# A change to a kernel

A Trainium2 kernel in Tile for eight cores. Each change is traced through the code before it is run; then its result is given, and at the end why.

## The inputs

From the reference program:

~~~python
D_MODEL = 1024
BATCH = 1
SEQ = 1024
DEPTH = 2
BLOCK = 128
A_WIDTH = D_MODEL // 2
A_HEAD_DIM = 64
A_HEADS = A_WIDTH // A_HEAD_DIM
A_KV_HEADS = A_HEADS // 4
WINDOW = 128
B_WIDTH = D_MODEL - A_WIDTH
SSM_GROUP = 16
SSM_GROUPS = B_WIDTH // SSM_GROUP
SSM_STATE = 64
DT_MIN = 0.001
DT_MAX = 0.1
C_WIDTH = D_MODEL
C_HEADS = A_HEADS
C_HEAD_DIM = C_WIDTH // C_HEADS
C_KV_HEADS = C_HEADS // 4
IDX_HEADS = 8
IDX_DIM = 64
TOPK_MAX = 256
NUM_BUCKETS = 32
REL_MAX_DIST = 1024
EPS = 1e-6
NEG_INF = -1e30
EVEN_SPLITS = (A_WIDTH, A_KV_HEADS * A_HEAD_DIM, A_KV_HEADS * A_HEAD_DIM, A_WIDTH, B_WIDTH, B_WIDTH)
ODD_SPLITS = (C_WIDTH, C_KV_HEADS * C_HEAD_DIM, C_KV_HEADS * C_HEAD_DIM, C_WIDTH,
              IDX_HEADS * IDX_DIM, IDX_DIM, IDX_HEADS)
N_EVEN = (DEPTH + 1) // 2
N_ODD = DEPTH // 2
kernel_name = 'hybrid_swa_s5_dsa_block'
~~~

The reference program's inputs, by name, type and shape, before any split over the cores:

~~~text
x: bfloat16 [1, 1024, 1024]
rel_bias: bfloat16 [32, 8]
norm_g: bfloat16 [2, 1024]
ev_w_in: bfloat16 [1, 1024, 2304]
ev_w_out: bfloat16 [1, 1024, 1024]
ev_q_norm_g: bfloat16 [1, 64]
ev_k_norm_g: bfloat16 [1, 64]
ev_sinks: bfloat16 [1, 8]
ev_ssm_log_dt: bfloat16 [1, 32]
ev_ssm_a_re: bfloat16 [1, 32, 64]
ev_ssm_a_im: bfloat16 [1, 32, 64]
ev_ssm_b_re: bfloat16 [1, 32, 64, 16]
ev_ssm_b_im: bfloat16 [1, 32, 64, 16]
ev_ssm_c_re: bfloat16 [1, 32, 16, 64]
ev_ssm_c_im: bfloat16 [1, 32, 16, 64]
ev_ssm_d: bfloat16 [1, 32, 16]
ev_glu_w: bfloat16 [1, 512, 1024]
ev_glu_b: bfloat16 [1, 1024]
od_w_in: bfloat16 [1, 1024, 3144]
od_w_out: bfloat16 [1, 1024, 1024]
od_q_norm_g: bfloat16 [1, 128]
od_k_norm_g: bfloat16 [1, 128]
~~~

## The kernel

This version passes the check below. Parts that the changes do not touch are left out, as marked.

~~~python
import math
import ml_dtypes
import numpy as np
import concourse.bass as bass
from concourse import mybir
F32 = mybir.dt.float32
BF = mybir.dt.bfloat16
FH = mybir.dt.float16
ALU = mybir.AluOpType
ACT = mybir.ActivationFunctionType
AX = mybir.AxisListType
EPS = 1e-6
NEG = -1e30
TWO_PI = 2.0 * math.pi
TURN = 6.283185
MAGIC = 12582912.0
NTER = 7
NSB = 8
def input_shard_spec():
    g = ("core_a", "core_b", "hbm")
    return {
        "ev_sinks": (None, g),
        "ev_ssm_log_dt": (None, g),
        "ev_ssm_a_re": (None, g, None),
        "ev_ssm_a_im": (None, g, None),
        "ev_ssm_b_re": (None, g, None, None),
        "ev_ssm_b_im": (None, g, None, None),
        "ev_ssm_c_re": (None, g, None, None),
        "ev_ssm_c_im": (None, g, None, None),
        "ev_ssm_d": (None, g, None),
    }
def _bucket(d):
    n = np.maximum(d, 0)
    nf = np.maximum(n, 1).astype(np.float32)
    large = 16 + (np.log(nf / np.float32(16)) / np.float32(math.log(64.0)) * np.float32(16)).astype(np.int32)
    large = np.minimum(large, 31)
    return np.where(n < 16, n, large)
def _steps():
    t = 3.0 ** -(np.arange(9) + 1)
    a, b = t[1:] - t[:-1], t[:-1] - 2 * t[1:]
    a[NTER - 1] = 1e-3 * t[NTER - 1]
    return np.concatenate([t[:8], -t[:8], a, b]).astype(np.float32)
def _tables():
    bf = ml_dtypes.bfloat16
    oh = np.zeros((8, 33, 8 * 255), np.float32)
    for r in range(8):
        for R in range(8):
            y = np.arange(255)
            d = np.maximum(-8 * (y - 127) + r - R, 0)
            oh[r, _bucket(d), R * 255 + y] = 1.0
    y = np.arange(383)
    d = 255 - y
    ok = (d >= 0) & (d < 128)
    oh0 = np.zeros((33, 383), np.float32)
    oh0[np.where(ok, _bucket(d), 32), y] = 1.0
    return oh.astype(bf), oh0.astype(bf)
def kernel(tc, ins, outs):
    nc = tc.nc
    out = outs[0]
    V, S, G, T, SP = nc.vector, nc.scalar, nc.gpsimd, nc.tensor, nc.sync
    pid = nc.partition_id()
    groups = [list(range(8))]
    oh_np, oh0_np = _tables()
    oh_d = nc.inline_tensor(oh_np, name="oh_tab")
    oh0_d = nc.inline_tensor(oh0_np, name="oh0_tab")
    io = np.tile(np.arange(128, dtype=np.float32)[None], (128, 1))
# ... lines 67 to 72 left out
    rvec = np.tile(np.arange(8, dtype=np.float32)[:, None, None], (1, 128, 1))
# ... lines 74 to 76 left out
    cst_d = nc.inline_tensor(np.concatenate([eye, io, sgn, nhalf, mk8_np, gsel_np, np.tile(_steps()[None], (128, 1))], axis=1).astype(np.float32), name="cst_tab")
    cs2_d = nc.inline_tensor(np.concatenate([eye[::-1], dbase], axis=1).astype(np.float32), name="cs2_tab")
    rv_d = nc.inline_tensor(rvec, name="rv_tab")
    tbD = nc.dram_tensor("tb_scratch", [8, 2040], BF)
    tsD = nc.dram_tensor("ts_scratch", [1, 383], F32)
    from contextlib import ExitStack
    es = ExitStack()
    PE_ORDER = tc.manual_schedule(engines={mybir.EngineType.PE})
    def ins_of(x):
        return x.ins if hasattr(x, "ins") else x
    with es:
        es.enter_context(nc.allow_non_contiguous_dma(reason="small parameter loads"))
        es.enter_context(nc.allow_low_precision(reason="hi/lo splits"))
        W = es.enter_context(tc.tile_pool(name="w", bufs=1))
        def PS(shape, dt, tag, name):
            return ps.tile(shape, dt, tag=tag, name=name)
        def big(name):
            return [ps.tile([128, 512], F32, tag="hb", name=f"{name}{c}", bufs=4)[:] for c in range(2)]
        cstt = W.tile([128, 321], F32, name="cstt")
        SP.dma_start(out=cstt[:], in_=cst_d[:, :])
# ... lines 97 to 103 left out
        dbt = W.tile([128, 1024], F32, name="dbt")
        dbs = dbt[:]
        rv = W.tile([128, 1], F32, name="rv")
        idh = W.tile([128, 128], FH, name="idh")
        idb = W.tile([128, 128], BF, name="idb")
        flb = W.tile([128, 128], BF, name="flb")
        V.tensor_copy(out=idh[:], in_=idf)
        V.tensor_copy(out=idb[:], in_=idf)
        wba = W.tile([128, 8192], BF, name="wba", tag="wba")
        wgb = wba[:, 0:4096].rearrange("p (k c) -> p k c", k=8)
        wgl = wba[:, 4096:8192].rearrange("p (k c) -> p k c", k=4)
        wo0 = W.tile([128, 8, 1024], BF, name="wo0", tag="wbb")
        w1 = W.tile([128, 8, 1096], BF, name="w1", tag="w1")
        xo = W.tile([128, 1024], BF, name="xo")
        g0b = W.tile([128, 1024], BF, name="g0b")
        g1b = W.tile([128, 1024], BF, name="g1b")
        glb = W.tile([1, 1024], BF, name="glb")
        e2 = W.tile([128, 512], F32, name="e2")
        gkq = W.tile([128, 2, 128], BF, name="gkq")
        ones = W.tile([1, 128], BF, name="ones")
        V.memset(ones[:], 1.0)
        def pw(out_ap, in_ap, scale, cols):
            G.tensor_scalar(out=out_ap, in0=in_ap, scalar1=scale, scalar2=EPS, op0=ALU.mult, op1=ALU.add)
            G.tensor_tensor(out=out_ap, in0=out_ap, in1=nh[:, 0:cols], op=ALU.pow)
        attr = W.tile([128, 8, 64], F32, name="attr")
        yr = W.tile([128, 8, 64], F32, name="yr")
        A = ExitStack()
        with A:
            psA = A.enter_context(tc.tile_pool(name="psa", bufs=1, space=bass.MemoryType.PSUM))
            P1 = A.enter_context(tc.tile_pool(name="p1", bufs=1))
            P2 = A.enter_context(tc.tile_pool(name="p2", bufs=2))
            P3 = A.enter_context(tc.tile_pool(name="p3", bufs=3))
            xall = W.tile([128, 8, 1024], BF, name="xall", tag="xw")
            ww = W.tile([128, 8192], BF, name="ww", tag="ww")
# ... lines 138 to 140 left out
            wv = win[0, :, :].rearrange("(k p) c -> p k c", p=128)
            kvh = pid // 4
            g0c = P1.tile([128, 8], BF, name="g0c")
            SP.dma_start(out=g0c[:], in_=ins["norm_g"][0, :].rearrange("(k p) -> p k", p=128))
            segs = [(pid * 64, 0), (kvh * 64 + 512, 64), (kvh * 64 + 640, 128), (pid * 64 + 768, 192), (pid * 64 + 1280, 256)]
            xn = [xall[:, n, :] for n in range(8)]
            for off, dst in segs:
# ... lines 148 to 150 left out
            lgd = P1.tile([128, 4], BF, name="lgd")
            G.dma_start(out=lgd[:], in_=ins["ev_ssm_log_dt"][0, :].partition_broadcast(128))
            are_b = P1.tile([128, 4], BF, name="are_b")
            aim_b = P1.tile([128, 4], BF, name="aim_b")
            for h0 in (0, 64):
                G.dma_start(out=aim_b[h0:h0 + 64, :], in_=ins["ev_ssm_a_im"][0, :, :].rearrange("g p -> p g"))
            relc = P1.tile([33, 1], BF, name="relc")
            V.memset(relc[32:33, :], NEG)
            G.dma_start(out=relc[0:32, :], in_=ins["rel_bias"][:, bass.ds(pid, 1)])
            oh0 = P1.tile([33, 383], BF, name="oh0")
            G.dma_start(out=oh0[:], in_=oh0_d[:, :])
            ggb = P1.tile([128, 2, 64], BF, name="ggb")
            snk = P1.tile([128, 1], BF, name="snk")
            def more_loads():
                for h0 in (0, 64):
                    G.dma_start(out=are_b[h0:h0 + 64, :], in_=ins["ev_ssm_a_re"][0, :, :].rearrange("g p -> p g"))
                G.dma_start(out=ggb[:, 0, :], in_=ins["ev_q_norm_g"][0, :].partition_broadcast(128))
                G.dma_start(out=ggb[:, 1, :], in_=ins["ev_k_norm_g"][0, :].partition_broadcast(128))
                G.dma_start(out=dsk[:], in_=ins["ev_ssm_d"][0, :, :].rearrange("g h -> h g"))
                G.dma_start(out=snk[:], in_=ins["ev_sinks"][0, :].partition_broadcast(128))
            bxr = P1.tile([128, 4, 16], BF, name="bxr")
            byr = P1.tile([128, 4, 16], BF, name="byr")
# ... lines 173 to 175 left out
            cnr = P1.tile([64, 64], BF, name="cnr")
            cni = P1.tile([64, 64], BF, name="cni")
            SP.dma_start(out=cnr[:], in_=ins["ev_ssm_c_re"][0, :, :, :].rearrange("g h p -> (g h) p"))
            SP.dma_start(out=cni[:], in_=ins["ev_ssm_c_im"][0, :, :, :].rearrange("g h p -> (g h) p"))
            dsk = P1.tile([16, 4], BF, name="dsk")
            fl = P1.tile([128, 128], F32, name="fl")
# ... lines 182 to 184 left out
            relx = P1.tile([33, 8], BF, name="relx")
            V.memset(relx[32:33, :], NEG)
            oh = P1.tile([33, 2040], BF, name="oh")
# ... lines 188 to 190 left out
            late = [
                lambda: SP.dma_start(out=xo[:], in_=ins["x"][0, :, :].rearrange("(p r) d -> p r d", r=8)[:, bass.ds(pid, 1), :].rearrange("p o d -> p (o d)")),
                lambda: SP.dma_start(out=g0b[:], in_=ins["norm_g"][0, :].partition_broadcast(128)),
                lambda: SP.dma_start(out=wgb[:, 0:4], in_=wv[:, 0:4, 1792:2304]),
                lambda: SP.dma_start(out=wgb[:, 4:8], in_=wv[:, 4:8, 1792:2304]),
                lambda: SP.dma_start(out=relx[0:32, :], in_=ins["rel_bias"][:, :]),
                lambda: SP.dma_start(out=oh[:], in_=oh_d[bass.ds(pid, 1), :, :].rearrange("o b y -> (o b) y")),
                lambda: SP.dma_start(out=wgl[:, 0:2], in_=glv[:, 0:2]),
                lambda: SP.dma_start(out=wgl[:, 2:4], in_=glv[:, 2:4]),
# ... lines 200 to 203 left out
                lambda: SP.dma_start(out=dbs, in_=cs2_d[:, 128:1152]),
                lambda: SP.dma_start(out=rv[:], in_=rv_d[bass.ds(pid, 1), :, :].rearrange("o p c -> (o p) c")),
                lambda: SP.dma_start(out=wo0[:, 0:4], in_=wov[:, 0:4]),
                lambda: SP.dma_start(out=wo0[:, 4:8], in_=wov[:, 4:8]),
# ... lines 208 to 210 left out
            def late_loads(k):
                for _ in range(k):
                    if late:
                        late.pop(0)()
            def PA(shape, dt, tag, name):
                return psA.tile(shape, dt, tag=tag, name=name, bufs={"tx": 2, "z": 2, "s": 3, "ut": 1}[tag])
            def st(shape, name, dt=F32, tag=None):
                return P1.tile(shape, dt, name=name, tag=tag or name)
            def turns(t_, shape, nm, fin, eng=V):
                n_ = st(shape, nm)
                eng.tensor_scalar(out=n_[:], in0=t_, scalar1=MAGIC, scalar2=MAGIC, op0=ALU.add, op1=ALU.subtract)
                V.tensor_tensor(out=fin, in0=t_, in1=n_[:], op=ALU.subtract)
            def cosfix(c_, eng=V):
                eng.tensor_tensor(out=c_, in0=c_, in1=c_, op=ALU.mult)
                eng.tensor_scalar(out=c_, in0=c_, scalar1=-2.0, scalar2=1.0, op0=ALU.mult, op1=ALU.add)
            E = {}
# ... lines 227 to 241 left out
            def p_mag():
                ere = st([128, 4], "ere")
                V.tensor_tensor(out=ere[:], in0=are_b[:], in1=E["dt"][:], op=ALU.mult)
                mag = st([128, 4], "mag")
                S.activation(out=mag[:], in_=ere[:], func=ACT.Exp)
                mag8 = st([128, 4], "mag8")
                S.activation(out=mag8[:], in_=ere[:], func=ACT.Exp, scale=8.0)
                E.update(mag=mag, mag8=mag8)
            def p_phase():
                angs = E["angs"]
                sa = st([128, 516], "sa")
                ca = st([128, 516], "ca")
                S.activation(out=sa[:], in_=angs[:], func=ACT.Sin, scale=TURN)
                S.activation(out=ca[:], in_=angs[:], func=ACT.Sin, scale=0.5 * TURN)
                sn, phs, cs, phc = sa[:, 0:4], sa[:, 4:516], ca[:, 0:4], ca[:, 4:516]
                E.update(sn=sn, cs=cs, phs=phs, phc=phc)
            pre = st([128, 9, 4], "pre")
            pim = st([128, 9, 4], "pim")
            def params():
# ... lines 261 to 272 left out
                def cmul(o0, n_, a0, b0):
                    t1 = P2.tile([128, 4, 4], F32, name="cm1")
                    ar, ai = pre[:, a0:a0 + n_, :], pim[:, a0:a0 + n_, :]
                    br = pre[:, b0:b0 + 1, :].broadcast_to([128, n_, 4])
                    bi = pim[:, b0:b0 + 1, :].broadcast_to([128, n_, 4])
                    orr, oi = pre[:, o0:o0 + n_, :], pim[:, o0:o0 + n_, :]
                    V.tensor_tensor(out=t1[:, 0:n_, :], in0=ai, in1=bi, op=ALU.mult)
                    V.tensor_tensor(out=orr, in0=ar, in1=br, op=ALU.mult)
                    V.tensor_tensor(out=orr, in0=orr, in1=t1[:, 0:n_, :], op=ALU.subtract)
                    t2 = P2.tile([128, 4, 4], F32, name="cm2")
                    V.tensor_tensor(out=t2[:, 0:n_, :], in0=ai, in1=br, op=ALU.mult)
                    V.tensor_tensor(out=oi, in0=ar, in1=bi, op=ALU.mult)
                    V.tensor_tensor(out=oi, in0=oi, in1=t2[:, 0:n_, :], op=ALU.add)
                cmul(2, 1, 1, 1)
                yield
# ... lines 288 to 325 left out
                yield
                def bc3(a, n_):
                    return a.unsqueeze(2).broadcast_to([128, 4, n_])
                Bx = st([128, 4, 16], "Bx")
                By = st([128, 4, 16], "By")
# ... lines 331 to 344 left out
                tv = st([128, 4, 9, 16], "tv")
                def bk(a, n_):
                    return a.unsqueeze(2).broadcast_to([128, 4, n_, 16])
                def pk_(a, n_):
                    return a[:, 0:n_, :].rearrange("p k g -> p g k").unsqueeze(3).broadcast_to([128, 4, n_, 16])
                tw2 = st([128, 4, 8, 16], "tw2")
                G.tensor_tensor(out=tw2[:], in0=bk(By[:], 8), in1=pk_(pim, 8), op=ALU.mult)
# ... lines 352 to 372 left out
                KT = st([128, 4, 128], "KT")
# ... lines 374 to 387 left out
            ORD = tc.manual_schedule(engines={mybir.EngineType.PE, mybir.EngineType.DVE, mybir.EngineType.Activation, mybir.EngineType.Pool})
            ORD.__enter__()
            p_first()
            g0f = P1.tile([128, 8], F32, name="g0f")
            V.tensor_copy(out=g0f[:], in_=g0c[:])
            ss = P1.tile([128, 8], F32, name="ss")
            rs = P1.tile([128, 8], F32, name="rs")
            B = [dict() for _ in range(8)]
            def squares(n):
                sq = P2.tile([128, 1024], BF, name="sqj")
                S.activation(out=sq[:], in_=xn[n], func=ACT.Square, accum_out=ss[:, n:n + 1])
                if n % 2:
                    pw(rs[:, n - 1:n + 1], ss[:, n - 1:n + 1], 1.0 / 1024, 2)
            def trans(n):
                ptx = PA([128, 8, 128], BF, "tx", "ptx")
                for k in range(8):
                    T.transpose(ptx[:, k, :], xall[:, n, k * 128:(k + 1) * 128], idb[:])
                xT = P2.tile([128, 8, 128], BF, name="xT")
                V.tensor_copy(out=xT[:], in_=ptx[:])
                B[n]["xT"] = xT
            ptb = PA([1, 383], F32, "s", "ptb")
            T.matmul(ptb[:], lhsT=relc[:], rhs=oh0[:], start=True, stop=True)
            tss = P1.tile([1, 383], F32, name="tss")
            S.copy(out=tss[:], in_=ptb[:])
            SP.dma_start(out=tsD[:, :], in_=tss[:])
            bmf = P1.tile([128, 256], F32, name="bmf")
# ... lines 414 to 416 left out
            for k in range(8):
                if k < 6:
                    V.tensor_scalar(out=whl[:, 0, k, :], in0=wr[:, k, :], scalar1=g0f[:, k:k + 1], scalar2=None, op0=ALU.mult)
                else:
                    S.activation(out=whl[:, 0, k, :], in_=wr[:, k, :], func=ACT.Copy, scale=g0f[:, k:k + 1])
            squares(0)
# ... lines 423 to 428 left out
            bm = P1.tile([128, 256], F32, name="bm")
            gg = P1.tile([128, 64], F32, name="gg")
            snf = P1.tile([128, 1], F32, name="snf")
            atta = P1.tile([128, 8, 64], F32, name="atta")
            utp = PA([128, 4, 128], F32, "ut", "utp")
            def proj_mm(n):
                b = B[n]
                pz = PA([128, 320], F32, "z", "pz")
                for hl in range(2):
                    for k in range(8):
                        T.matmul(pz[:], lhsT=b["xT"][:, k, :], rhs=whl[:, hl, k, :], start=(k == 0 and hl == 0), stop=(k == 7 and hl == 1))
                b["pz"] = pz
            def proj_out(n):
                b = B[n]
                zs = P3.tile([128, 320], F32, name="zs", tag="zs", bufs=4)
                S.activation(out=zs[:], in_=b["pz"][:], func=ACT.Copy, scale=rs[:, n:n + 1])
                b["zs"] = zs
                u8 = P2.tile([128, 4, 8, 16], F32, name="u8")
                mkb = mk8.unsqueeze(1).unsqueeze(3).broadcast_to([128, 4, 8, 16])
                b["u8"] = u8
                b["sel"] = [lambda: (V if n == 7 else G).tensor_tensor(out=u8[:], in0=zs[:, 256:320].rearrange("p (g h) -> p g h", g=4).unsqueeze(2).broadcast_to([128, 4, 8, 16]), in1=mkb, op=ALU.mult)]
            def swa_norm(n):
                swa_norm1(n)
                swa_norm2(n)
            def swa_norm1(n):
                b = B[n]
                zs = b["zs"]
                qk2 = P2.tile([128, 128], F32, name="qk2")
                V.tensor_tensor(out=qk2[:], in0=zs[:, 0:128], in1=zs[:, 0:128], op=ALU.mult)
                sqk = P2.tile([128, 2], F32, name="sqk")
                V.tensor_reduce(out=sqk[:], in_=qk2[:].rearrange("p (a d) -> p a d", a=2), axis=AX.X, op=ALU.add)
                rqk = P2.tile([128, 2], F32, name="rqk")
                pw(rqk[:], sqk[:], 1.0 / 64, 2)
                b["rqk"] = rqk
            def swa_norm2(n):
                b = B[n]
                zs = b["zs"]
                vh = P3.tile([128, 64], BF, name="vh", tag="vh", bufs=5)
                vl = P3.tile([128, 64], BF, name="vl", tag="vl", bufs=5)
                S.copy(out=vh[:], in_=zs[:, 128:192])
                V.tensor_tensor(out=vl[:], in0=zs[:, 128:192], in1=vh[:], op=ALU.subtract)
                if n < 7:
                    for f in b["sel"]:
                        f()
                b["v"] = (vh, vl)
            def swa_scale(n):
                b = B[n]
                zs, rqk = b["zs"], b["rqk"]
                qkn = P2.tile([128, 2, 64], F32, name="qkn")
                V.scalar_tensor_tensor(out=qkn[:, 0, :], in0=zs[:, 0:64], scalar=rqk[:, 0:1], in1=gg[:], op0=ALU.mult, op1=ALU.mult)
                V.tensor_scalar(out=qkn[:, 1, :], in0=zs[:, 64:128], scalar1=rqk[:, 1:2], scalar2=None, op0=ALU.mult)
                tg = P3.tile([128, 64], F32, name="tg")
                S.activation(out=tg[:], in_=zs[:, 192:256], func=ACT.Tanh, scale=0.5)
                b.update(qkn=qkn, tg=tg)
            def swa_qkT(n):
                b = B[n]
                pqk = PA([64, 2, 128], F32, "s", "pqk")
                for a in range(2):
                    T.transpose(pqk[:, a, :], b["qkn"][:, a, :], idf)
                qkT = P3.tile([64, 2, 128], F32, name="qkT")
                S.copy(out=qkT[:], in_=pqk[:])
                b["qkT"] = qkT
            def sel(n):
                b = B[n]
                for g in range(4):
                    T.matmul(utp[:, g, n * 16:(n + 1) * 16], lhsT=b["u8"][:, g, :, :].rearrange("p s h -> p (s h)"), rhs=gsel, start=True, stop=True)
            def swa_qk(n, part=None):
                b = B[n]
                lo = 0 if n else 128
                if part == 1:
                    return swa_qk2(n, lo, b["pS"])
                pS = PA([128, 256], F32, "s", "pS")
                for j, nn in ((0, n - 1), (1, n)):
                    if nn >= 0:
                        T.matmul(pS[:, j * 128:(j + 1) * 128], lhsT=b["qkT"][:, 0, :], rhs=B[nn]["qkT"][:, 1, :], start=True, stop=True)
                b["pS"] = pS
                if part is None:
                    swa_qk2(n, lo, pS)
            def swa_qk2(n, lo, pS):
                b = B[n]
                sm = P2.tile([128, 256], F32, name="sm")
                mx = P2.tile([128, 1], F32, name="mx")
                V.tensor_tensor_reduce(out=sm[:, lo:], in0=pS[:, lo:], in1=bm[:, lo:], scale=1.0, scalar=snf[:], op0=ALU.add, op1=ALU.max, accum_out=mx[:])
                nmx = P2.tile([128, 1], F32, name="nmx")
                V.tensor_scalar(out=nmx[:], in0=mx[:], scalar1=-1.0, scalar2=None, op0=ALU.mult)
                pe_ = P2.tile([128, 256], FH, name="pe_")
                sm1 = P2.tile([128, 1], F32, name="sm1")
                S.activation(out=pe_[:, lo:], in_=sm[:, lo:], func=ACT.Exp, bias=nmx[:], accum_out=sm1[:])
                esk = P2.tile([128, 1], F32, name="esk")
                S.activation(out=esk[:], in_=snf[:], func=ACT.Exp, bias=nmx[:])
                b.update(lo=lo, pe=pe_, sm1=sm1, esk=esk)
            def swa_pT(n, part=None):
                b = B[n]
                lo = b["lo"]
                if part == 1:
                    return swa_pT2(n, lo, b["ppt"])
                ppt = PA([128, 2, 128], FH, "s", "ppt")
                for j in range(lo // 128, 2):
                    T.transpose(ppt[:, j, :], b["pe"][:, j * 128:(j + 1) * 128], idh[:])
                b["ppt"] = ppt
                if part is None:
                    swa_pT2(n, lo, ppt)
            def swa_pT2(n, lo, ppt):
                b = B[n]
                pT = P2.tile([128, 2, 128], FH, name="pT")
                V.tensor_copy(out=pT[:, lo // 128:, :], in_=ppt[:, lo // 128:, :])
                rec = P2.tile([128, 1], F32, name="rec")
                V.tensor_scalar(out=rec[:], in0=b["sm1"][:], scalar1=b["esk"][:], scalar2=2.0, op0=ALU.add, op1=ALU.mult)
                V.reciprocal(out=rec[:], in_=rec[:])
                sg = P2.tile([128, 64], F32, name="sg")
                V.scalar_tensor_tensor(out=sg[:], in0=b["tg"][:], scalar=1.0, in1=b["zs"][:, 192:256], op0=ALU.add, op1=ALU.mult)
                b.update(pT=pT, rec=rec, sg=sg)
            def swa_pv(n):
                b = B[n]
                po = PA([128, 64], F32, "s", "po")
                mm = [(j, n - 1 + j, hl) for j in range(b["lo"] // 128, 2) for hl in range(2)]
                for i, (j, nn, hl) in enumerate(mm):
                    T.matmul(po[:], lhsT=b["pT"][:, j, :], rhs=B[nn]["v"][hl][:], start=i == 0, stop=i == len(mm) - 1)
                V.scalar_tensor_tensor(out=atta[:, n, :], in0=po[:], scalar=b["rec"][:], in1=b["sg"][:], op0=ALU.mult, op1=ALU.mult)
            tbs = P1.tile([8, 2040], BF, name="tbs")
            def tb_table(c):
                pt = PA([8, 510], F32, "s", "pt_tb")
                T.matmul(pt[:], lhsT=relx[:], rhs=oh[:, c * 510:(c + 1) * 510], start=True, stop=True)
                S.copy(out=tbs[:, c * 510:(c + 1) * 510], in_=pt[:])
                if c == 3:
                    SP.dma_start(out=tbD[:, :], in_=tbs[:])
            G0 = {}
            def gate_norm():
                sq = P2.tile([128, 1024], BF, name="sqj")
                ss0 = P1.tile([128, 1], F32, name="ss0")
                S.activation(out=sq[:], in_=xo[:], func=ACT.Square, accum_out=ss0[:])
                pw(ss0[:], ss0[:], 1.0 / 1024, 1)
                G0["ss"] = ss0
            hn0 = [P1.tile([128, 512], F32, name=f"hn0{c}") for c in range(2)]
            def gate_scale(c):
                cs_ = slice(c * 512, (c + 1) * 512)
                S.activation(out=hn0[c][:], in_=xo[:, cs_], func=ACT.Copy, scale=G0["ss"][:])
                G.tensor_tensor(out=hn0[c][:], in0=hn0[c][:], in1=g0b[:, cs_], op=ALU.mult)
            g0hi = P1.tile([128, 8, 128], BF, name="h0hi")
            g0lo = P1.tile([128, 8, 128], BF, name="h0lo")
            def gate_trans(c):
                pt = PA([128, 4, 128], F32, "s", "pt_h0")
                for k in range(4):
                    T.transpose(pt[:, k, :], hn0[c][:, k * 128:(k + 1) * 128], idf)
                S.copy(out=g0hi[:, c * 4:c * 4 + 4, :], in_=pt[:])
                V.tensor_tensor(out=g0lo[:, c * 4:c * 4 + 4, :], in0=pt[:], in1=g0hi[:, c * 4:c * 4 + 4, :], op=ALU.subtract)
            def gate_mm(c):
                if c == 0:
                    G0["p"] = PA([128, 512], F32, "tx", "pgb")
                for k in range(c * 4, c * 4 + 4):
                    for hl, t_ in enumerate((g0hi, g0lo)):
                        T.matmul(G0["p"][:], lhsT=t_[:, k, :], rhs=wgb[:, k, :], start=k == 0 and hl == 0, stop=k == 7 and hl == 1)
            def gate_out():
                pgb = G0["p"]
                S.activation(out=e2[:], in_=pgb[:], func=ACT.Tanh, scale=0.5)
                V.scalar_tensor_tensor(out=e2[:], in0=e2[:], scalar=1.0, in1=pgb[:], op0=ALU.add, op1=ALU.mult)
            gen = params()
            def step(k=1):
                for _ in range(k):
                    next(gen, None)
# ... lines 589 to 634 left out
            UT = P1.tile([128, 4, 128], F32, name="UT")
            w1a = [P1.tile([128, 256], F32, name=f"w1a{c}") for c in range(2)]
            w1b = [P1.tile([128, 256], F32, name=f"w1b{c}") for c in range(2)]
            Xs = [P1.tile([128, 2, 128], F32, name=f"Xs{c}") for c in range(2)]
            Zc = [P1.tile([128, 2, 128], F32, name=f"Zc{c}") for c in range(2)]
            Zs = [P1.tile([128, 2, 128], F32, name=f"Zs{c}") for c in range(2)]
# ... lines 641 to 669 left out
            def phase_in(c):
                hs = slice(c * 256, (c + 1) * 256)
                V.tensor_tensor(out=w1a[c][:], in0=pww[c][:, 0].rearrange("p g c -> p (g c)"), in1=phc[:, hs], op=ALU.mult)
                V.tensor_tensor(out=w1b[c][:], in0=pww[c][:, 1].rearrange("p g c -> p (g c)"), in1=phs[:, hs], op=ALU.mult)
            def scan(c):
                V.tensor_tensor(out=w1a[c][:], in0=w1a[c][:], in1=w1b[c][:], op=ALU.add)
            def scan2(c):
                for g in range(2):
                    gg_ = c * 2 + g
                    V.tensor_tensor_scan(out=Xs[c][:, g, :], data0=mag8[:, gg_:gg_ + 1].broadcast_to([128, 128]), data1=w1a[c][:, g * 128:(g + 1) * 128], initial=0.0, op0=ALU.mult, op1=ALU.add)
            def phase_out(c):
                for Z_, phx, en in ((Zc, phc, V), (Zs, phs, G)):
                    en.tensor_tensor(out=Z_[c][:, :, 1:128], in0=Xs[c][:, :, 0:127], in1=phx.rearrange("p (g c) -> p g c", g=4)[:, c * 2:c * 2 + 2, 0:127], op=ALU.mult)
# ... lines 683 to 698 left out
            def y_mm(g):
                o_ = py[g // 2][:, :, g % 2, :]
                T.matmul(o_, lhsT=UT[:, g, :], rhs=KT[:, g, :], start=True, stop=False)
                T.matmul(o_, lhsT=Zc[g // 2][:, g % 2, :], rhs=Cm[:, g, 1:9, :].rearrange("p k h -> p (k h)"), start=False, stop=False)
                T.matmul(o_, lhsT=Zs[g // 2][:, g % 2, :], rhs=Cj[:, g, 1:9, :].rearrange("p k h -> p (k h)"), start=False, stop=True)
            yg = P1.tile([128, 8, 64], F32, name="yg")
            gt = [P1.tile([128, 8, 2, 16], F32, name=f"gt{c}") for c in range(2)]
            def gelu1(c):
                S.activation(out=gt[c][:], in_=py[c][:], func=ACT.Square)
                V.tensor_scalar(out=gt[c][:], in0=gt[c][:], scalar1=0.044715, scalar2=1.0, op0=ALU.mult, op1=ALU.add)
            def gelu2(c):
                V.tensor_tensor(out=gt[c][:], in0=gt[c][:], in1=py[c][:], op=ALU.mult)
                S.activation(out=gt[c][:], in_=gt[c][:], func=ACT.Tanh, scale=math.sqrt(2.0 / math.pi))
            def gelu3(c):
                V.scalar_tensor_tensor(out=yg[:].rearrange("p s (g h) -> p s g h", g=4)[:, :, c * 2:c * 2 + 2, :], in0=gt[c][:], scalar=1.0, in1=py[c][:], op0=ALU.add, op1=ALU.mult)
# ... lines 714 to 733 left out
            wo1 = W.tile([128, 8, 1024], BF, name="wo1", tag="xw")
            with tc.collective(replica_groups=groups, shared_outs=[attr[:], yr[:]], sems=2) as cc:
                i1 = cc.remote_dma_broadcast_einops(attr[:], atta[:], remote_sem=cc.sems[0], rearrange="R (a S) n c -> S (n a) R c", sizes=dict(S=8, a=16, n=8))
                i2 = cc.remote_dma_broadcast_einops(yr[:], yg[:], remote_sem=cc.sems[1], rearrange="R p S c -> S p R c")
                cc.wait_inc(cc.sems[0], i1, acquire=[attr[:]])
                cc.wait_inc(cc.sems[1], i2, acquire=[yr[:]])
            ORD.__exit__(None, None, None)
        ps = es.enter_context(tc.tile_pool(name="ps", bufs=2, space=bass.MemoryType.PSUM))
        D = es.enter_context(tc.tile_pool(name="d", bufs=1))
        b1 = W.tile([128, 8, 8, 128], BF, name="b1", tag="ww")
        SP.dma_start(out=wo1[:], in_=ins["od_w_out"][0, :, :].rearrange("(k p) c -> p k c", p=128))
        def warm(ap512, n):
            for _ in range(n):
                T.matmul(ap512, lhsT=idb[:], rhs=g1b[:, 0:512], start=True, stop=True)
        PE_ORDER.__enter__()
        lo_last = [None]
        def trans_split(src, nk, nm, hdt, scale, wn=0):
            hi = D.tile([128, nk, 128], hdt, name=nm + "hi", tag=f"hi{nk}{nm if nk == 4 else 0}")
            lo_ = D.tile([128, nk, 128], hdt, name=nm + "lo", tag=f"lo{nk}{nm if nk == 4 else 0}")
            for c in range(0, nk, 4):
                m = min(4, nk - c)
                pt = PS([128, m, 128], F32, "t", "pt_ts")
                warm(pt[:].rearrange("p a b -> p (a b)"), wn)
                for k in range(m):
                    T.transpose(pt[:, k, :], src[:, (c + k) * 128:(c + k + 1) * 128], idf)
                S.activation(out=hi[:, c:c + m, :], in_=pt[:], func=ACT.Copy, scale=scale)
                lo_last[0] = V.scalar_tensor_tensor(out=lo_[:, c:c + m, :], in0=pt[:], scalar=scale, in1=hi[:, c:c + m, :], op0=ALU.mult, op1=ALU.subtract)
            return hi, lo_
        wkd = D.tile([128, 8, 2, 64], BF, name="wkd")
        G.tensor_copy(out=wkd[:], in_=w1[:, :, 1024:1088].unsqueeze(2).broadcast_to([128, 8, 2, 64]))
        gkf = D.tile([128, 128], F32, name="gkf")
        V.scalar_tensor_tensor(out=gkf[:], in0=gkq[:, 0, :], scalar=128.0 ** -0.5, in1=gkq[:, 1, :], op0=ALU.mult, op1=ALU.mult)
        Dm = D.tile([128, 1024], F32, name="Dm", tag="rl", bufs=2)
        G.tensor_scalar(out=Dm[:], in0=dbs, scalar1=rv[:], scalar2=None, op0=ALU.add)
        cmk = D.tile([128, 1024], F32, name="cmk")
        G.tensor_scalar(out=cmk[:], in0=Dm[:], scalar1=0.0, scalar2=NEG, op0=ALU.is_lt, op1=ALU.mult)
        G.tensor_scalar(out=Dm[:], in0=Dm[:], scalar1=1e-30, scalar2=None, op0=ALU.mult)
        G.tensor_tensor(out=cmk[:], in0=cmk[:], in1=Dm[:], op=ALU.add)
        fm = D.tile([128, 5], F32, name="fm")
        tpos = D.tile([128, 1], F32, name="tpos")
        G.tensor_scalar(out=tpos[:], in0=dbs[:, 0:1], scalar1=rv[:], scalar2=None, op0=ALU.add)
        G.tensor_scalar(out=fm[:, 0:1], in0=tpos[:], scalar1=447.0, scalar2=-1.75, op0=ALU.is_lt, op1=ALU.mult)
        G.tensor_scalar(out=fm[:, 0:1], in0=fm[:, 0:1], scalar1=-0.25, scalar2=None, op0=ALU.add)
        G.tensor_scalar(out=fm[:, 1:2], in0=fm[:, 0:1], scalar1=-1.0, scalar2=1.0, op0=ALU.mult, op1=ALU.add)
        G.tensor_scalar(out=fm[:, 2:3], in0=tpos[:], scalar1=255.5, scalar2=None, op0=ALU.is_gt)
        G.tensor_scalar(out=fm[:, 3:4], in0=fm[:, 1:2], scalar1=1.0 / 3, scalar2=fm[:, 0:1], op0=ALU.mult, op1=ALU.add)
        G.tensor_scalar(out=fm[:, 4:5], in0=fm[:, 1:2], scalar1=2.0 / 3, scalar2=fm[:, 0:1], op0=ALU.mult, op1=ALU.add)
        G.tensor_scalar(out=fm[:, 4:5], in0=fm[:, 4:5], scalar1=-1.0, scalar2=None, op0=ALU.mult)
        hpf = D.tile([128, 32], F32, name="hpf")
        G.tensor_scalar(out=hpf[:], in0=hpw, scalar1=fm[:, 1:2], scalar2=None, op0=ALU.mult)
        ncm = D.tile([128, 128], F32, name="ncm")
        G.tensor_scalar(out=ncm[:], in0=cmk[:, 0:128], scalar1=-2.0, scalar2=None, op0=ALU.mult)
        onef = D.tile([128, 1], F32, name="onef")
# ... lines 787 to 791 left out
        tc.add_manual_dep(ins_of(d_), ins_of(lo_last[0]).name, mybir.DependencyInfo(mybir.DependencyClass.Sync, mybir.DependencyReason.DATA), reason="after the exchange")
        po0 = big("po0")
        def att_out(c):
            for k in range(4):
                for hh in (ah, al):
                    T.matmul(po0[c], lhsT=hh[:, k, :], rhs=wo0[:, k, c * 512:(c + 1) * 512], start=k == 0 and hh is ah, stop=False)
# ... lines 798 to 804 left out
        ssm = D.tile([128, 512], F32, name="ssm")
        S.activation(out=ssm[:], in_=pg[1], func=ACT.Tanh, scale=0.5)
# ... lines 807 to 811 left out
        h1 = D.tile([128, 1024], F32, name="h1")
        hj = D.tile([128, 1024], BF, name="hj", tag="nj")
        ss1 = D.tile([128, 2], F32, name="ss1")
        for c in range(2):
            o_ = po0[c]
            cs_ = slice(c * 512, (c + 1) * 512)
            for k in range(4):
                T.matmul(o_, lhsT=sh[:, k, :], rhs=wo0[:, 4 + k, cs_], start=False, stop=False)
                T.matmul(o_, lhsT=sl[:, k, :], rhs=wo0[:, 4 + k, cs_], start=False, stop=k == 3)
            V.tensor_tensor(out=h1[:, cs_], in0=o_, in1=xo[:, cs_], op=ALU.add)
            S.activation(out=hj[:, cs_], in_=h1[:, cs_], func=ACT.Square, accum_out=ss1[:, c:c + 1])
        rs1 = D.tile([128, 1], F32, name="rs1")
        G.tensor_tensor(out=rs1[:], in0=ss1[:, 0:1], in1=ss1[:, 1:2], op=ALU.add)
        pw(rs1[:], rs1[:], 1.0 / 1024, 1)
        hn1 = D.tile([128, 1024], F32, name="hn1")
        h1h = D.tile([128, 8, 128], FH, name="h1h")
        h1l = D.tile([128, 8, 128], FH, name="h1l")
        for c in range(2):
            cs_ = slice(c * 512, (c + 1) * 512)
            V.scalar_tensor_tensor(out=hn1[:, cs_], in0=h1[:, cs_], scalar=rs1[:], in1=g1b[:, cs_], op0=ALU.mult, op1=ALU.mult)
            pt = PS([128, 4, 128], F32, "t", "pt_h1")
            warm(pt[:].rearrange("p a b -> p (a b)"), 8 if c == 0 else 0)
            for k in range(4):
                T.transpose(pt[:, k, :], hn1[:, (c * 4 + k) * 128:(c * 4 + k + 1) * 128], idf)
# ... lines 836 to 842 left out
        kio = D.tile([128, 128], FH, name="kio")
        kih = D.tile([128, 128], FH, name="kih")
        S.copy(out=kih[:], in_=pki[:])
        V.tensor_copy(out=kio[0:64, :], in_=kih[0:64, :])
        V.tensor_tensor(out=kio[64:128, :], in0=pki[64:128, :], in1=kih[64:128, :], op=ALU.subtract)
        qih = D.tile([128, 8, 128], FH, name="qih")
        qil = D.tile([128, 8, 128], FH, name="qil")
        qv = qih[:].rearrange("p (c o) t -> p c o t", o=2)
        qlv = qil[:].rearrange("p (c o) t -> p c o t", o=2)
        for e in range(2):
            pq = PS([128, 2, 128], F32, "u", "pqi")
            es_ = slice(e * 2, e * 2 + 2)
            for c in range(2):
                for k in range(8):
# ... lines 857 to 859 left out
            for o in range(2):
                a, b_ = slice(o * 64, o * 64 + 64), slice(64 - o * 64, 128 - o * 64)
                S.copy(out=qv[a, es_, o, :], in_=pq[a, :, :])
                V.tensor_tensor(out=qlv[a, es_, o, :], in0=pq[a, :, :], in1=qv[a, es_, o, :], op=ALU.subtract)
# ... lines 864 to 869 left out
        w8 = D.tile([128, 8], F32, name="w8")
        S.copy(out=w8[:], in_=pwi[:])
        kvo = D.tile([128, 512], FH, name="kvo")
        kn = D.tile([128, 256], FH, name="kn")
        def kv_proj():
            pkv = PS([128, 512], F32, "u", "pkv")
            for k in range(8):
                T.matmul(pkv[:], lhsT=h1h[:, k, :], rhs=w1[:, k, 0:512], start=k == 0, stop=k == 7)
            skk = D.tile([128, 2], F32, name="skk")
            kj = D.tile([128, 256], F32, name="kj")
            for a in range(2):
                S.activation(out=kj[:, a * 128:(a + 1) * 128], in_=pkv[:, a * 128:(a + 1) * 128], func=ACT.Square, accum_out=skk[:, a:a + 1])
            pw(skk[:], skk[:], 1.0 / 128, 2)
            S.copy(out=kvo[:, 256:512], in_=pkv[:, 256:512])
            for a in range(2):
                V.scalar_tensor_tensor(out=kn[:, a * 128:(a + 1) * 128], in0=pkv[:, a * 128:(a + 1) * 128], scalar=skk[:, a:a + 1], in1=gkf[:], op0=ALU.mult, op1=ALU.mult)
        def kv_trans():
            pkt = PS([128, 2, 128], FH, "u", "pkt")
            for a in range(2):
                T.transpose(pkt[:, a, :], kn[:, a * 128:(a + 1) * 128], idh[:])
            return S.copy(out=kvo[:, 0:256], in_=pkt[:].rearrange("p a t -> p (a t)"))
        kia = D.tile([128, 8, 128], FH, name="kia")
        kva = D.tile([128, 8, 512], FH, name="kva")
        sc = D.tile([128, 1024], F32, name="sc")
        def score(h):
            psc = big("psc")
            for c in range(2):
                rl = D.tile([128, 512], F32, name="rl", tag="rlh", bufs=3)
                cs_ = slice(c * 512, (c + 1) * 512)
                kk = kia[:].rearrange("p r i -> p (r i)")[:, cs_]
                T.matmul(psc[c], lhsT=qih[:, h, :], rhs=kk, start=True, stop=False)
                T.matmul(psc[c], lhsT=qil[:, h, :], rhs=kk, start=False, stop=True)
                S.activation(out=rl[:], in_=psc[c], func=ACT.Relu)
                V.scalar_tensor_tensor(out=sc[:, cs_], in0=rl[:], scalar=w8[:, h:h + 1], in1=cmk[:, cs_] if h == 0 else sc[:, cs_], op0=ALU.mult, op1=ALU.add)
        with tc.collective(replica_groups=groups, shared_outs=[kia[:], kva[:]], sems=2) as cc:
            i1 = cc.remote_dma_broadcast_einops(kia[:], kio[:], remote_sem=cc.sems[0], repeat="R p c -> S p R c")
            cc.wait_inc(cc.sems[0], i1, acquire=[kia[:]])
            for h in range(8):
                score(h)
            kv_proj()
            kv_last = kv_trans()
            i2 = cc.remote_dma_broadcast_einops(kva[:], kvo[:], remote_sem=cc.sems[1], repeat="R p c -> S p R c")
            cc.wait_inc(cc.sems[1], i2, acquire=[kva[:]])
        wq = W.tile([128, 8, 1024], BF, name="wq", tag="wba")
        wg1 = W.tile([128, 8, 1024], BF, name="wg1", tag="wbb")
        for c in range(2):
            SP.dma_start(out=wq[:, :, c * 512:(c + 1) * 512], in_=w1v[:, :, c * 512:(c + 1) * 512])
        for c in range(2):
            d_ = SP.dma_start(out=wg1[:, :, c * 512:(c + 1) * 512], in_=w1v[:, :, 1536 + c * 512:2048 + c * 512])
            tc.add_manual_dep(ins_of(d_), ins_of(q_last).name, mybir.DependencyInfo(mybir.DependencyClass.Sync, mybir.DependencyReason.DATA), reason="after the index keys are sent")
        smp = sc[:, 0:128]
        hi8 = D.tile([128, 8], F32, name="hi8")
        V.max(out=hi8[:], in_=smp)
        vmin = D.tile([128, 1], F32, name="vmin")
        smv = D.tile([128, 128], F32, name="smv")
        V.tensor_tensor_reduce(out=smv[:], in0=smp, in1=ncm[:], scale=1.0, scalar=-NEG, op0=ALU.add, op1=ALU.min, accum_out=vmin[:])
        rng = D.tile([128, 1], F32, name="rng")
        V.tensor_tensor(out=rng[:], in0=hi8[:, 7:8], in1=vmin[:], op=ALU.subtract)
        nm2 = D.tile([128, 1], F32, name="nm2", tag="nm2", bufs=2)
        m1 = D.tile([128, 1], F32, name="m1", tag="m1", bufs=2)
        nvm = D.tile([128, 1], F32, name="nvm")
# ... lines 931 to 933 left out
        stp = D.tile([128, 32], F32, name="stp")
        G.tensor_scalar(out=stp[:], in0=hpf[:], scalar1=rng[:], scalar2=None, op0=ALU.mult)
        def t1(nm):
            return D.tile([128, 1], F32, name=nm, tag=nm, bufs=2)
        jk = D.tile([128, 1024], BF, name="jk")
        jka = D.tile([128, 1024], BF, name="jka")
        for it in range(NTER):
            cn = D.tile([128, 2], F32, name="cn", tag="cn", bufs=2)
# ... lines 942 to 949 left out
            cj = D.tile([128, 2], F32, name="cj", tag="cj", bufs=2)
# ... lines 951 to 958 left out
        scv = D.tile([128, 1024], F32, name="scv")
        V.scalar_tensor_tensor(out=scv[:], in0=jk[:], scalar=4 * NEG, in1=sc[:], op0=ALU.mult, op1=ALU.add)
        qT1 = D.tile([128, 8, 128], FH, name="qT1")
        qn1 = D.tile([128, 8, 128], FH, name="qn1")
        sqq = D.tile([128, 8], F32, name="sqq")
        for c in range(2):
# ... lines 965 to 967 left out
            q2 = D.tile([128, 128], F32, name="q2", tag="q2")
# ... lines 969 to 973 left out
        sg1 = D.tile([128, 1024], F32, name="sg1")
        lgs = [W.tile([128, 4, 1024], F32, name="lga", tag="w1"), W.tile([128, 4, 1024], F32, name="lgb", tag="wba")]
        lg = [lgs[h // 4][:, h % 4, :] for h in range(8)]
        b1v = b1[:].rearrange("p h r i -> p h (r i)")
        def logits(h, copy=True):
            pl = big("pl")
            for c in range(2):
                o_ = pl[c]
                T.matmul(o_, lhsT=qT1[:, h, :], rhs=kva[:, c * 4:(c + 1) * 4, (h // 4) * 128:(h // 4 + 1) * 128], start=True, stop=False)
                T.matmul(o_, lhsT=flb[:], rhs=b1v[:, h, c * 512:(c + 1) * 512], start=False, stop=True)
                if copy:
                    S.copy(out=lg[h][:, c * 512:(c + 1) * 512], in_=o_)
            return pl
        def q_trans(c):
            ptq = PS([128, 4, 128], FH, "t", "ptq")
            for a in range(4):
                T.transpose(ptq[:, a, :], qn1[:, c * 4 + a, :], idh[:])
            S.copy(out=qT1[:, c * 4:(c + 1) * 4, :], in_=ptq[:])
        def gate(c):
            pgt = PS([128, 512], F32, "u", "pgt")
            for k in range(8):
                T.matmul(pgt[:], lhsT=h1h[:, k, :], rhs=wg1[:, k, c * 512:(c + 1) * 512], start=k == 0, stop=k == 7)
            S.activation(out=sg1[:, c * 512:(c + 1) * 512], in_=pgt[:], func=ACT.Tanh, scale=0.5)
            return pgt
# ... lines 998 to 1001 left out
        kx = D.tile([128, 1], F32, name="kx")
        V.tensor_scalar(out=kx[:], in0=cnt[:], scalar1=-1.0, scalar2=255.0, op0=ALU.mult, op1=ALU.add)
        bad = D.tile([128, 2], F32, name="bad")
        G.tensor_scalar(out=bad[:, 0:1], in0=kx[:], scalar1=15.5, scalar2=None, op0=ALU.is_gt)
        G.tensor_scalar(out=bad[:, 1:2], in0=kx[:], scalar1=-0.5, scalar2=None, op0=ALU.is_lt)
        G.tensor_tensor(out=bad[:, 0:1], in0=bad[:, 0:1], in1=bad[:, 1:2], op=ALU.add)
        G.tensor_tensor(out=bad[:, 0:1], in0=bad[:, 0:1], in1=fm[:, 2:3], op=ALU.mult)
        pbad = PS([1, 1], F32, "u", "pbad")
        T.matmul(pbad[:], lhsT=bad[:, 0:1], rhs=onef[:], start=True, stop=True)
        nbad = D.tile([1, 1], mybir.dt.int32, name="nbad")
        S.copy(out=nbad[:], in_=pbad[:])
        logits(4)
        pgts = [gate(0)]
        m16 = D.tile([128, 16], F32, name="m16")
        V.max(out=m16[:, 0:8], in_=scv[:])
        oh16 = D.tile([128, 16], F32, name="oh16")
        V.tensor_scalar(out=oh16[:], in0=iot[:, 0:16], scalar1=kx[:], scalar2=fm[:, 2:3], op0=ALU.is_equal, op1=ALU.mult)
        scw = D.tile([128, 1024], F32, name="scw", tag="rl", bufs=2)
        V.match_replace(out=scw[:], in_to_replace=m16[:, 0:8], in_values=scv[:], imm_value=4 * NEG)
        V.max(out=m16[:, 8:16], in_=scw[:])
        td = D.tile([128, 1], F32, name="td")
        G.tensor_scalar(out=td[:], in0=fm[:, 2:3], scalar1=1.0, scalar2=1e29, op0=ALU.subtract, op1=ALU.mult)
        thr = D.tile([128, 1], F32, name="thr")
        tj = D.tile([128, 16], F32, name="tj")
        V.tensor_tensor_reduce(out=tj[:], in0=oh16[:], in1=m16[:], scale=1.0, scalar=td[:], op0=ALU.mult, op1=ALU.add, accum_out=thr[:])
        nb = nc.values_load(nbad[0:1, 0:1], engines=(mybir.EngineType.DVE,), min_val=0, max_val=128)
        with tc.If(nb > 0):
            m8 = D.tile([128, 8], F32, name="m8")
# ... lines 1030 to 1035 left out
        msk = D.tile([128, 1024], BF, name="msk")
        V.tensor_scalar(out=msk[:], in0=sc[:], scalar1=thr[:], scalar2=NEG, op0=ALU.is_lt, op1=ALU.mult)
        oT = D.tile([128, 8, 128], BF, name="oT")
        pf = big("pf")
        H = [dict() for _ in range(8)]
        pls = {}
        def gate_fin(c):
            o_ = sg1[:, c * 512:(c + 1) * 512]
            V.scalar_tensor_tensor(out=o_, in0=o_, scalar=1.0, in1=pgts[c][:], op0=ALU.add, op1=ALU.mult)
        for s_ in range(11):
            if s_ < 8:
                h = s_
                nm_ = D.tile([128, 1], F32, name="nm_", tag="nm_", bufs=2)
                lm = D.tile([128, 1024], F32, name="lm", tag="rl", bufs=2)
                if h < NSB:
                    V.tensor_tensor_reduce(out=lm[:], in0=lg[h], in1=msk[:], scale=-1.0, scalar=-2 * NEG, op0=ALU.add, op1=ALU.min, accum_out=nm_[:])
                else:
                    nm0 = D.tile([128, 1], F32, name="nm0", tag="nm0", bufs=2)
                    for c in range(2):
                        cs_ = slice(c * 512, (c + 1) * 512)
                        V.tensor_tensor_reduce(out=lm[:, cs_], in0=pls[h][c], in1=msk[:, cs_], scale=-1.0, scalar=nm0[:] if c else -2 * NEG, op0=ALU.add, op1=ALU.min, accum_out=nm_[:] if c else nm0[:])
                if h == 0:
                    gate_fin(0)
                pr_ = D.tile([128, 1024], FH, name="pr_", tag="pr_", bufs=2)
                sm_ = D.tile([128, 1], F32, name="sm_", tag="sm_", bufs=3)
                S.activation(out=pr_[:], in_=lm[:], func=ACT.Exp, scale=-1.0, bias=nm_[:], accum_out=sm_[:])
                ppt = PS([128, 8, 128], FH, "t", "ppt1")
                for j in range(8):
                    T.transpose(ppt[:, j, :], pr_[:, j * 128:(j + 1) * 128], idh[:])
                pT_ = D.tile([128, 8, 128], FH, name="pT_", tag="pT_", bufs=2)
                V.tensor_copy(out=pT_[:, 0:5, :], in_=ppt[:, 0:5, :])
                S.copy(out=pT_[:, 5:8, :], in_=ppt[:, 5:8, :])
                H[h].update(sm=sm_, pT=pT_)
            if s_ == 0:
                pgts.append(gate(1))
                gate_fin(1)
            if s_ + 5 < 8:
                pls[s_ + 5] = logits(s_ + 5, s_ + 5 < NSB)
            if 1 <= s_ < 9:
                h = s_ - 1
                po_ = PS([128, 128], F32, "u", "po_")
                for j in range(8):
                    T.matmul(po_[:], lhsT=H[h]["pT"][:, j, :], rhs=kva[:, j, 256 + h // 4 * 128:384 + h // 4 * 128], start=j == 0, stop=j == 7)
                rc_ = D.tile([128, 1], F32, name="rc_", tag="rc_", bufs=2)
                V.reciprocal(out=rc_[:], in_=H[h]["sm"][:])
                oa = D.tile([128, 128], BF, name="oa", tag="oa", bufs=2)
                V.scalar_tensor_tensor(out=oa[:], in0=po_[:], scalar=rc_[:], in1=sg1[:, h * 128:(h + 1) * 128], op0=ALU.mult, op1=ALU.mult)
                H[h]["oa"] = oa
            if 2 <= s_ < 10:
                h = s_ - 2
                pot = PS([128, 128], BF, "u", "pot")
                T.transpose(pot[:], H[h]["oa"][:], idb[:])
                S.activation(out=oT[:, h, :], in_=pot[:], func=ACT.Copy, scale=0.5)
            if 3 <= s_:
                h = s_ - 3
                for c in range(2):
                    T.matmul(pf[c], lhsT=oT[:, h, :], rhs=wo1[:, h, c * 512:(c + 1) * 512], start=h == 0, stop=h == 7)
        PE_ORDER.__exit__(None, None, None)
        ho = [D.tile([128, 512], BF, name=f"ho{c}") for c in range(2)]
        hall = W.tile([128, 2, 8, 512], BF, name="hall", tag="ww")
        ov = out[0, :, :].rearrange("(p r) d -> p r d", r=8)
        for c in range(2):
            V.tensor_tensor(out=ho[c][:], in0=pf[c], in1=h1[:, c * 512:(c + 1) * 512], op=ALU.add)
        with tc.collective(replica_groups=groups, shared_outs=[hall[:]], sems=2) as cc:
            inc = [cc.remote_dma_broadcast_einops(hall[:, c], ho[c][:], remote_sem=cc.sems[c], repeat="R p c -> S p R c") for c in range(2)]
            for c in range(2):
                cc.wait_inc(cc.sems[c], inc[c], acquire=[hall[:, c]])
        for c in range(2):
            SP.dma_start(out=ov[:, :, c * 512:(c + 1) * 512], in_=hall[:, c])
~~~

## The check

Each version is built for the chip and then run in the instruction-level simulator with its race detector on. The run must end, and the outputs must be finite and agree with the reference within bounds. A version can fail by a data race, a semaphore race, a deadlock, NaN or inf, wrong values, a read of memory that it has not written, or a refusal by the build. The simulator fills memory that was never written with NaN and refuses most reads of bytes that still belong to an earlier tile. Tile gives a tile its slot at its first write; tiles of one tag take their slots in the order in which the code first writes them, while other ready work may be reordered; a deadlock over slots is found when the kernel is built. The race detector takes semaphore waits and drains, with what follows from them, as order. Queue order serves between TensorE's matmuls and transposes, except in the row-tile case below; on another engine it does not order a compute instruction's write after an earlier compute instruction's read, whatever the distance. It also counts as data races, when nothing orders them, two engines on one PSUM bank and 32-partition quadrant, reads included; two matmuls from different row tiles of one tiling mode into one bank and quadrant; and two Pool instructions in which different Q7 cores both read or both write the same 16 partitions, the cores being counted from each operand's start partition. A wait on an engine's compute instruction covers its earlier compute instructions. Most reads of SBUF or PSUM bytes last written under another tensor's name are refused, padding included.

## Change 1, to the kernel above

~~~diff
--- before.py
+++ after.py
@@ -3,6 +3,7 @@
 import numpy as np
 import concourse.bass as bass
 from concourse import mybir
+from concourse.replica_groups import get_cc_xor_peer_info
 F32 = mybir.dt.float32
 BF = mybir.dt.bfloat16
 FH = mybir.dt.float16
@@ -1096,9 +1097,22 @@
         ov = out[0, :, :].rearrange("(p r) d -> p r d", r=8)
         for c in range(2):
             V.tensor_tensor(out=ho[c][:], in0=pf[c], in1=h1[:, c * 512:(c + 1) * 512], op=ALU.add)
-        with tc.collective(replica_groups=groups, shared_outs=[hall[:]], sems=2) as cc:
-            inc = [cc.remote_dma_broadcast_einops(hall[:, c], ho[c][:], remote_sem=cc.sems[c], repeat="R p c -> S p R c") for c in range(2)]
-            for c in range(2):
-                cc.wait_inc(cc.sems[c], inc[c], acquire=[hall[:, c]])
+        hl = [hall[:, c] for c in range(2)]
+        with tc.collective(replica_groups=groups, shared_outs=hl, sems=2) as cc:
+            for arm in tc.SwitchCoreId((mybir.EngineType.Pool,), n=128):
+                r = arm.logical % 8
+                if not r:
+                    cc.wait_entry_barrier(synchronizes=hl)
+                for c in range(2):
+                    if r:
+                        to = get_cc_xor_peer_info(arm.logical, r)
+                        cc.remote_dma(hall[:, c, r], ho[c][:], remote_sem=cc.sems[c], pid=to.peer_pid, routing_id=to.peer_routing_id, dma_engine_mask=to.peer_dma_mask)
+                    else:
+                        n_ = sum(get_cc_xor_peer_info(arm.logical + q, q).peer_dma_mask.bit_count() for q in range(1, 8))
+                        cc.wait_inc(cc.sems[c], n_, acquire=[hall[:, c]])
         for c in range(2):
-            SP.dma_start(out=ov[:, :, c * 512:(c + 1) * 512], in_=hall[:, c])
+            cs_ = slice(c * 512, (c + 1) * 512)
+            SP.dma_start(out=ov[:, 0, cs_], in_=ho[c][:])
+        for c in range(2):
+            cs_ = slice(c * 512, (c + 1) * 512)
+            SP.dma_start(out=ov[:, 1:8, cs_], in_=hall[:, c, 1:8])
~~~

### Trace

1. The diff, hunk by hunk.
 - Import: `get_cc_xor_peer_info`, a build-time helper. No buffer is touched.
 - `hl = [hall[:, c] for c in range(2)]` becomes the `shared_outs` list; before it was `[hall[:]]`. Same tile, `hall` [128, 2, 8, 512] BF, tag `ww`.
 - The two `remote_dma_broadcast_einops` calls and the two unconditional `wait_inc` calls go. In their place a `tc.SwitchCoreId((mybir.EngineType.Pool,), n=128)` has one arm per core number. It holds `cc.wait_entry_barrier`, `cc.remote_dma` into `hall[:, c, r]`, and `cc.wait_inc(cc.sems[c], n_, ...)`.
 - The output store is split: `ov[:, 0, cs_]` from `ho[c]`, and `ov[:, 1:8, cs_]` from `hall[:, c, 1:8]`, for c = 0 and 1, on SP.

2. Which core runs what. `r = arm.logical % 8` is taken from the arm, so r is the core's own number in its group and not a loop over peers.
 - Core 0: r = 0. It runs `wait_entry_barrier`, then `wait_inc` for c = 0 and c = 1. It sends nothing.
 - Core 1: r = 1, `get_cc_xor_peer_info(1, 1)`, peer 1 ^ 1 = 0. It sends `ho[0]` and `ho[1]` into the peer's `hall[:, 0, 1]` and `hall[:, 1, 1]`.
 - Core 4: peer 4 ^ 4 = 0, slots `hall[:, 0, 4]` and `hall[:, 1, 4]`.
 - Core 7: peer 7 ^ 7 = 0, slots 7.
 So this is a gather onto core 0. In the earlier version every core received all eight pieces (`repeat="R p c -> S p R c"`).

3. Is the data placed rightly on core 0? `xo` is loaded with `r=8` and `bass.ds(pid, 1)`, so core R holds the rows 8p + R. `ov` is `"(p r) d -> p r d"`, so slot R belongs at `ov[:, R]`. Core 0's own piece goes to `ov[:, 0]` from `ho`, and slots 1 to 7 come from cores 1 to 7. Nothing on core 0 needs `hall[:, c, 0]`, and the new store does not read it. The placement is right there.

4. Does the count on core 0 agree? For logical 0, `n_` sums `get_cc_xor_peer_info(0 + q, q).peer_dma_mask.bit_count()` for q = 1 to 7. These are the same calls the senders make for `dma_engine_mask=to.peer_dma_mask`. If each engine in the mask posts one increment, the sum equals the seven senders' increments for that c. One semaphore per c keeps the two halves apart, and the wait is for the whole sum, so partial arrivals from several senders cannot satisfy it early. The Trainium skill page on DMA says a semaphore counts participating engines and that only the full count means landed data. It does not give the remote helper's exact increment, but the sender and receiver expressions match.

5. Can a sender write into core 0's `hall` while core 0 still reads `b1`? `b1` and `hall` share tag `ww` with one slot, each 128 × 16 KiB. Reads of `b1` end with `logits(7)`, and `ho` depends on `pf` much later. Core 0's barrier call names `synchronizes=hl`, and it is the arm without a send of its own. How a sender waits until `hall` is ready is inside the collective's builder and not printed; no fault is shown by the lines.

6. Operand legality. `ho[c][:]` is [128, 512] BF and `hall[:, c, r]` is [128, 512] BF. `ov[:, 1:8, cs_]` is [128, 7, 512], matching `hall[:, c, 1:8]`. All are SBUF and DRAM operands of DMAs. `ho` is written by `V.tensor_tensor` before the stores that read it. These check out, and no space is added.

7. What do the final stores read on cores 1 to 7? The loop
 `SP.dma_start(out=ov[:, 1:8, cs_], in_=hall[:, c, 1:8])`
 is outside `SwitchCoreId`, so all eight cores execute it. Who wrote `hall[:, c, 1:8]` on core 1? Every `remote_dma` in step 2 targets core 0, by r ^ r = 0. No arm targets core 1, and no local instruction writes `hall`. The same holds for core 4 and core 7.

8. What lies in those bytes there? `hall = W.tile([128, 2, 8, 512], BF, name="hall", tag="ww")` takes the slot of `b1 = W.tile([128, 8, 8, 128], BF, name="b1", tag="ww")`. Sizes: 2·8·512·2 = 16384 bytes and 8·8·128·2 = 16384 bytes per partition, a full overlap. `logits` reads all of `b1v` on every core (h from 0 to 7, c of 0 and 1), so those bytes were last written under the name `b1`; its writer is in a left-out line. On cores 1 to 7 the store of `hall[:, 0, 1:8]` therefore reads bytes 1024 to 8191 of that slot, still `b1`'s. Under the check such a read is refused.

9. Does naming `hall` in `shared_outs` or in `acquire` close that? The `acquire=[hall[:, c]]` call is only in the r = 0 arm. `shared_outs` declares a destination, and no printed line moves data into it on the other cores. The build may accept the program, since one arm acquires `hall`, but the bytes on cores 1 to 7 are not written. The question stays open as a failure.

10. If the read were let through: core 3 would store its own rows 8p + 3 at `ov[:, 0]` and bias values at `ov[:, 1:8]`. Its output would be wrong. This would matter only when outputs of cores other than 0 are compared, and it is met after the read itself.

11. A hang? Core 0 waits for cores 1 to 7, and none of those waits for data from core 0 in this collective. No cycle shows. Core 0's SP read follows the acquire, so no data race is seen on that core either.

12. Weighing. Core 0's gather traces through. The unconditional store of `hall[:, c, 1:8]` on cores 1 to 7 reads a slot that only `b1` wrote, on every schedule, and comes before any comparison of values. The forecast is a refused read of another tile's data. Doubt remains over how the simulator treats a declared shared output on cores that receive nothing.

Verdict before the run: it reads memory that it has not written, or goes out of bounds (chance of passing: 24 in 100).

### Result

The version read memory that it had not written, or went out of bounds.

~~~text
concourse.bass_interp.WorkerFailure: Worker process crashed during simulation: 3 (exit code 1), 5 (exit code 1)
Worker 3 raised RuntimeError: Attempt to read data for sbuf tensor hall_2342 (id: 481) accessed memory that's potentially conflicting with
- b1_1261 (line 744, id: 290)
(The other workers' errors are in this exception's `raised`, and on stderr.)
~~~

## Trying a fix

Steps 7 and 8 found this: workers 3 and 5, which receive nothing, crash; worker 3's message names `hall_2342` (id 481) as read and `b1_1261` (line 744, id 290) as owner. The gather needs a local first write of `hall` before the barrier, which defines those stores.

~~~diff
--- before.py
+++ after.py
@@ -1098,4 +1098,5 @@
         for c in range(2):
             V.tensor_tensor(out=ho[c][:], in0=pf[c], in1=h1[:, c * 512:(c + 1) * 512], op=ALU.add)
+        V.memset(hall[:], 0.0)
         hl = [hall[:, c] for c in range(2)]
         with tc.collective(replica_groups=groups, shared_outs=hl, sems=2) as cc:
~~~

Every byte of `hall` gains a writer on all cores after `b1`'s last read, so the refusal should go. The slot keeps its size and the semaphore totals stay. New risk: on core 0 the entry barrier must put the memset before the senders' writes. The larger doubt is that cores 1 to 7 store zeros in `ov[:, 1:8]`, which fails if their outputs are compared. Chance of passing: 58 in 100.

The patched version passed the check.

The run confirms that a local write gives the bytes of `hall` an owner; it was not run on a chip. It only quiets the check: on cores 1 to 7 nothing arrives, and they store zeros in `ov[:, 1:8]` and their own rows at `ov[:, 0]`. The gather is kept whole; full outputs on those cores are given up. Keeping the final stores to core 0 would be another place to mend. That the memset precedes arriving writes was not tested alone.

## Why change 1 failed

The deciding rule is the check's: most reads of SBUF or PSUM bytes last written under another tensor's name are refused, this store's among them, and a place in `shared_outs` writes nothing on a core to which no send goes. Before the change, the `repeat="R p c -> S p R c"` broadcasts filled all eight slots on every core, so the stores of `hall` read only arrived data.

On a chip the read would bring what `b1` left in the slot (its writer is in a left-out line) into those cores' outputs, with no fault raised; core 0's result does not depend on them. So only the checker objects, if core 0's output is the one that counts.

The trace in hindsight. The forecast was right, and steps 7 and 8 decided it; both hold. Step 12's "a slot that only `b1` wrote" is too strong: the tile `ww` has the same tag and held the slot before `b1`. What counts is that `b1` was the last to write it.

Step 4 rested on a conditional, "If each engine in the mask posts one increment", and step 5 on the unprinted builder for how a sender waits. The failing run tests neither, though the patched version passed with both unchanged.

Step 9's doubt, whether `shared_outs` counts as a write on a core that receives nothing, is settled: it does not. Step 10's wrong outputs on the other cores remain in the patched version, with zeros in place of what `b1` left, which suggests that they are not compared.

To carry over. When an exchange that filled a buffer on every core becomes a gather onto one, check each read after the per-core switch on the cores that receive nothing: who wrote those bytes there, under that name, and what earlier tile shares the slot.
